# A change to a kernel

A Trainium2 kernel in raw Bass. Each change is traced through the code before it is run; then its result is given, and at the end why.

## The inputs

From the reference program:

~~~python
D_MODEL = 1024
BATCH = 1
SEQ = 512
DEPTH = 2
GRID_W = 64
CTX_LEN = 256
HEAD_DIM = 64
GROUP_W = D_MODEL // 4
N_HEADS = GROUP_W // HEAD_DIM
N_KV_HEADS = N_HEADS // 2
GQ = N_HEADS // N_KV_HEADS
KV_W = N_KV_HEADS * HEAD_DIM
IN_W = 5 * GROUP_W + 2 * (GROUP_W + 2 * KV_W)
SHORT_CONV = 3
CONF_CONV = 31
WINDOW = 128
Q_BLOCK = 128
N_EXPERTS = 16
EXPERT_FF = D_MODEL
CAPACITY_FACTOR = 2
ROPE_THETA = 10000.0
EPS = 1e-6
DEPTH_2 = 1
ROPE_THETA_2 = 500000.0
D_FF = 2816
MLA_HEADS = 8
MLA_Q_RANK = 256
MLA_KV_RANK = 128
MLA_NOPE = 64
MLA_ROPE = 32
MLA_V = 64
MLA_WIDTH = MLA_HEADS * MLA_V
DIFF_HEADS = 4
DIFF_HEAD_DIM = 64
DIFF_ROT = DIFF_HEAD_DIM // 4
DIFF_WIDTH = DIFF_HEADS * 2 * DIFF_HEAD_DIM
IN_SPLITS = (MLA_Q_RANK, MLA_KV_RANK, MLA_ROPE, DIFF_WIDTH, DIFF_WIDTH, DIFF_WIDTH, D_MODEL, D_MODEL)
IN_COLS = sum(IN_SPLITS)
_first_inputs = second_inputs
_narrow_inputs = second_inputs
_drawn_inputs = setup_inputs
def setup_inputs(seed=0):
    out = dict(first_inputs(seed))
    for name, value in second_inputs(seed + 1).items():
        if name != "x":
            out[name + "_2"] = value
    return out
def setup_inputs(seed=0):
    import zlib
    import numpy as np
    out = dict(_drawn_inputs(seed))
    spreads = {}
    factors = {'sink': 8.0,
     'q_norm_g': 8.0,
     'k_norm_g': 8.0,
     'diff_lam_q2_2': 7.208,
     'diff_lam_k2_2': 7.208}
    for name, (base, spread) in spreads.items():
        noise = np.random.default_rng([zlib.crc32(name.encode()), seed]).standard_normal(out[name].shape)
        drawn = base * np.exp(spread * noise) if base else spread * noise
        out[name] = __import__('jax').numpy.asarray(drawn.astype(out[name].dtype))
    for name, factor in factors.items():
        out[name] = (out[name] * factor).astype(out[name].dtype)
    return out
~~~

## The kernel

This version passes the check below. Parts that the changes do not touch are left out, as marked.

~~~python
from contextlib import ExitStack
import numpy as np
import concourse.bass as bass
from concourse import mybir
F32 = mybir.dt.float32
U32 = mybir.dt.uint32
I32 = mybir.dt.int32
F32R = mybir.dt.float32r
BF16 = mybir.dt.bfloat16
ALU = mybir.AluOpType
ACT = mybir.ActivationFunctionType
AX = mybir.AxisListType
P = 128
D = 1024
KD = D // P
SEQ = 512
# ... lines 17 to 19 left out
NTOK = SEQ + CTX
LAYERS = 2
# ... lines 22 to 25 left out
EXPERTS = 16
# ... lines 27 to 31 left out
BANKS = 8
# ... lines 33 to 37 left out
F_CHUNKS = D_FF // P
# ... lines 39 to 41 left out
L_QK = NOPE + ROT
LATENT = Q_RANK + KV_RANK + ROT
D_HEADS, D_ROT = 4, 16
D_W = D_HEADS * 2 * HD
GATES = LATENT + 3 * D_W
THETA = 500000.0
# ... lines 48 to 53 stand in the diff
        self.signals = dict(signals or {})
        for b, n in enumerate(bank_uses):
            if n:
                self.signals[f"bank{b}"] = n
        self.units = list(units)
# ... lines 59 to 61 left out
    def at(self, signal, n):
        return self.base.get(signal, 0) + n
def place_stages(stages):
    total = {}
    unit = 0
# ... lines 67 to 69 left out
        stage.first_unit = unit
# ... lines 71 to 84 left out
class Steps:
    def __init__(self, eng, sem):
        self.eng, self.sem, self.n, self.turns = eng, sem, 0, 0
    def __call__(self, ins):
        ins.then_inc(self.sem, 1)
        self.n += 1
        self.eng.wait_ge(self.sem, self.turns + self.n)
    def later(self, ins):
        ins.then_inc(self.sem, 1)
# ... lines 94 to 101 left out
def block_one_stages(a):
    stages = []
    def weight_unit(source, cols):
        lo, hi = cols
        def load(slot):
# ... lines 107 to 123 stand in the diff
        parts = 2 if l == 0 else 1
        groups = n_chunks * parts
        spans = [(0, 512), (512, 1024), (1024, CONV_COLS)]
        units = []
        for lo, hi in spans:
            g = (hi // P) * parts - 1
            units.append((weight_unit(a["w_in"][l], (lo, hi)), (g % BANKS, g // BANKS)))
        stages.append(Stage("conv_in", l, bank_uses=[(groups - b + BANKS - 1) // BANKS for b in range(BANKS)],
                            units=units, parts=parts))
        last_pair = ((all_tiles - 1) % 3 * 2, (all_tiles - 1) // 3)
        stages.append(Stage(
            "qkv", l, bank_uses=[2, 0, 2, 0, 2, 0, all_tiles, all_tiles],
            signals=dict(head_sums=all_tiles, head_roots=all_tiles, qk_ready=all_tiles),
            units=[(weight_unit(a["w_in"][l], (CONV_COLS + 512 * j, CONV_COLS + 512 * j + 512)), last_pair)
                   for j in range(2)]))
        units = heads_of(l)
# ... lines 140 to 143 left out
        stages.append(Stage(
            "attend", l, bank_uses=[n_units // 2, 0, n_units // 2, 0, n_units, sum(wide), groups, groups],
            signals=dict(neg_max=n_units, sink_exp=sinks),
# ... lines 147 to 158 left out
        stages.append(Stage("route", l, bank_uses=[1, 1, 1 if l == 0 else 0, 1],
                            signals=dict(logit_exp=1, affinity=1, ranked=1), tiles=tiles))
        uses = [EXPERTS + 1, EXPERTS + 1, EXPERTS, 2 * EXPERTS, EXPERTS, 2 * EXPERTS, EXPERTS, EXPERTS]
        stages.append(Stage("experts", l, bank_uses=uses, repeat_units=6 * EXPERTS,
                            signals=dict(gathered0=8 * EXPERTS + 16, gathered1=8 * EXPERTS + 16, scattered=16 * EXPERTS, y_free=EXPERTS + 2,
# ... lines 164 to 167 left out
def block_two_stages(a):
    def unit(source, rows, cols):
        (r0, r1), (c0, c1) = rows, cols
        k = (r1 - r0) // P
        def load(slot):
            out = slot[:, 0:k * (c1 - c0)].rearrange("p (k n) -> p k n", k=k)
            return out, source[r0:r1, c0:c1].rearrange("(k p) n -> p k n", p=P)
        return load
    def gain_norm(gain, turned=True, split=False):
        st = norm_stage("norm" if turned else "norm_rows", 0, range(ST), row=0, scale=0, shift=None, store=False)
# ... lines 178 to 184 left out
    def ffn(which):
        units = []
# ... lines 187 to 191 left out
        up = Stage("ffn_up", which, bank_uses=[len(range(b // 2, F_CHUNKS, 4)) for b in range(BANKS)],
                   signals=dict(w_high=2 * F_CHUNKS, w_split=2 * F_CHUNKS), units=units)
        units = []
# ... lines 195 to 198 left out
        down = Stage("ffn_down", which, bank_uses=[1] * BANKS, units=units,
                     signals=dict(down_read=F_CHUNKS - 1, w_high=F_CHUNKS, w_split=F_CHUNKS))
# ... lines 201 to 203 left out
    for half in range(2):
        c = 4 * half + 3
        cols = (512 * half, 512 * half + 512)
# ... lines 207 to 212 left out
    return [
# ... lines 214 to 224 left out
        Stage("attend_two", bank_uses=[n_units // 2] * 4 + [groups // 2] * 4,
              signals=dict(neg_max=n_units, y_sum=4 * D_HEADS, y_root=4 * D_HEADS, y_rows=groups)),
        Stage("merge", bank_uses=[KD // 2] * BANKS,
              signals=dict(merged=KD, w_high=3 * KD, w_split=3 * KD, rows_high=2 * KD, rows_split=2 * KD), units=merge_units),
# ... lines 229 to 238 left out
def norm_stage(name, layer, tiles, row, scale, shift, store):
# ... lines 240 to 244 left out
    signals = dict(rows_loaded=32 if shift is not None else 16, mean_root=len(tiles), h_ready=len(tiles))
# ... lines 246 to 248 left out
    return Stage(name, layer, bank_uses=uses, signals=signals, tiles=tiles, row=row, scale=scale, shift=shift, store=store)
def two_blocks_kernel(nc, a, out, stages):
    with ExitStack() as ctx:
        def sb(name, shape, dtype=F32):
            return ctx.enter_context(nc.sbuf_tensor(name, shape, dtype))
# ... lines 254 to 257 left out
        sem = Semaphores()
        mods_rows = [nc.dram_tensor(f"mods_rows{l}", [2, 6 * D], F32).ap() for l in range(LAYERS)]
        h_rows = [nc.dram_tensor(f"h_rows{l}", [NTOK, D], F32).ap() for l in range(LAYERS)]
        moe_rows = [nc.dram_tensor(f"moe_rows{l}", [NTOK, D], F32).ap() for l in range(LAYERS)]
        bank = ctx.enter_context(nc.psum_tensor("bank", [P, BANKS, BANK], F32))
        slots_at = (nc.sbuf_base + 31) // 32 * 32
        slots = sb("slots", [P, SLOTS, SLOT])
        X_at = (nc.sbuf_base + 31) // 32 * 32
        X = sb("X", [P, ST + CT, D])
        HT_at = (nc.sbuf_base + 31) // 32 * 32
        HT = sb("HT", [P, KD, NTOK])
        ident = sb("ident", [P, P])
        band = sb("band", [P, 2, P])
        mean_of = sb("mean_of", [P, P])
        rope_cos = sb("rope_cos", [P, ST, HD])
        rope_sin = sb("rope_sin", [P, ST, HD])
        head_gain = sb("head_gain", [P, LAYERS, 6, HD])
        conv_a_w = sb("conv_a_w", [P, LAYERS, 2, TAPS_A])
        conv_b_w = sb("conv_b_w", [P, LAYERS, 2, TAPS_B])
# ... lines 277 to 283 stand in the diff
        done_mark = sb("done_mark", [P, 4])
        arena_at = (nc.sbuf_base + 31) // 32 * 32
        arena = sb("arena", [P, 20800])
        def rounded(name, base, first, *shape):
            return nc.alloc_sbuf_tensor_at(name, [P, *shape], F32R, offset=base + 4 * first)
        low_slots = rounded("low_slots", slots_at, 0, SLOTS, KD, 512)
        at = [0]
        def carve_rounded(name, *shape):
            first = at[0]
            at[0] += int(np.prod(shape))
            assert at[0] <= arena.shape[1], at[0]
            return rounded(name, arena_at, first, *shape)
        def carve(*shape):
# ... lines 297 to 300 left out
            if len(shape) == 2:
                return v.rearrange("p (a b) -> p a b", a=shape[0])
            if len(shape) == 3:
                return v.rearrange("p (a b c) -> p a b c", a=shape[0], b=shape[1])
# ... lines 305 to 309 left out
        conv_a_gate = carve(2, NTOK)
        V = carve(ST + CT, 2 * P)
        h_tok = carve(2, D)
        mod = carve(2, D)
        probs = carve(2, NTOK)
# ... lines 315 to 324 stand in the diff
        squares = probsT[:, 0, 0:6 * HD]
        y_tok = mod.rearrange("p a b -> p (a b)")[:, 0:4 * P].rearrange("p (a b) -> p a b", a=2)
        u_sq = sig
        u_rstd = mod.rearrange("p a b -> p (a b)")[:, 0:NTOK]
        NS = CAP_X + CAP_C
        at[0] = 2 * LEN_A + 2 * LEN_B
# ... lines 331 to 345 left out
        at[0] = 0
# ... lines 347 to 355 left out
        at[0] = at_y
# ... lines 357 to 360 left out
        at[0] = at_y
        qk_diff = carve(2, 2 * D_W)
        at[0] = 0
# ... lines 364 to 371 left out
        at[0] = 0
# ... lines 373 to 390 left out
        zeros = squares2
# ... lines 392 to 397 left out
        def at_bank(stage, b, use):
            return stage.at(f"bank{b}", use + 1)
        def pe_may_fill(pe, stage, b, use):
            if isinstance(use, int) and stage.at(f"bank{b}", use) == 0:
                return
            pe.wait_ge(sem[f"free{b}"], stage.at(f"bank{b}", use))
        def slot_of(unit):
            return slots[:, unit % SLOTS, :]
# ... lines 406 to 418 left out
        def pe_wait_unit(pe, unit):
            pe.wait_ge(sem[f"loaded{unit % SLOTS}"], 16 * (unit // SLOTS + 1))
# ... lines 421 to 424 left out
        def tile_cols(t):
            return slice(t * P, t * P + P)
        block = ctx.enter_context(nc.Block())
        @block.sync
        def _(sp):
            readers = []
            def load(unit, out_in):
                out_, in_ = out_in
                if unit >= SLOTS:
# ... lines 434 to 440 stand in the diff
                    load(unit, make(slot_of(unit)))
                    if isinstance(b, int):
                        readers.append((sem[f"full{b}"], at_bank(stage, b, use)))
                    else:
                        readers.append((sem[b], stage.at(b, use + 1)))
                if stage.name != "experts":
                    continue
                l, first = stage.layer, stage.first_unit
                mats = (a["w_gate"], a["w_up"], a["w_gate"], a["w_up"], a["w_down"], a["w_down"])
                def part(expert, j):
                    half = j // 2 if j < 4 else j - 4
                    source = mats[j][l]
                    if isinstance(expert, int):
                        source = source[expert]
                    else:
                        source = source[bass.ds(expert, 1), :, :].rearrange("a d f -> (a d) f")
# ... lines 457 to 459 left out
                def load_half(expert, u, half):
                    slot = slot_of(first + u).rearrange("p (k n) -> p k n", k=KD)
# ... lines 462 to 465 left out
                for u in range(SLOTS):
                    name, value = readers[first + u - SLOTS]
                    sp.wait_ge(name, value)
# ... lines 469 to 471 left out
                def rest_of_pair(pair, last):
                    for u in range(SLOTS, 12 if last else 12 + SLOTS):
                        sp.wait_ge(sem["half_read"], stage.at("half_read", u - SLOTS + 1) + pair * 12)
                        load_half(2 * pair + u // 6, u, 0)
                        b, use = reader(2 * pair + (u - SLOTS) // 6, (u - SLOTS) % 6)
                        sp.wait_ge(sem[f"full{b}"], at_bank(stage, b, use))
# ... lines 478 to 487 left out
        def _(pe):
            def product(out_, pairs, signal=None):
                for n, (lhsT, rhs) in enumerate(pairs):
                    mm = pe.matmul(out_, lhsT, rhs, start=(n == 0), stop=(n == len(pairs) - 1))
                if signal is not None:
# ... lines 493 to 504 stand in the diff
                    for half in range(2):
                        b = 2 * (i % 4) + half
                        pe_may_fill(pe, st, b, i // 4)
                        for c in range(4):
                            k = 4 * half + c
                            mm = pe.transpose(bank[:, b, tile_cols(c)], h_tok[:, i % 2, tile_cols(k)], ident[:, :])
                        mm.then_inc(sem[f"full{b}"], 1)
            def conv_in(st):
                parts = st.facts["parts"]
                for c in range(CONV_COLS // P):
                    unit = st.first_unit + c // 4
                    pe_wait_unit(pe, unit)
# ... lines 517 to 524 left out
            def qkv(st):
                def turned(i):
                    pe.wait_ge(sem["qk_ready"], st.at("qk_ready", i + 1))
                    keys_only = st.layer == 1 and i >= ST
                    for kind in range(2):
                        pe_may_fill(pe, st, 6 + kind, i)
                        for c in ([2] if keys_only else range(3)):
                            mm = pe.transpose(bank[:, 6 + kind, tile_cols(c)],
                                              qk_tok[:, i % 2, tile_cols(3 * kind + c)], ident[:, :])
                        mm.then_inc(sem[f"full{6 + kind}"], 1)
                for i in range(ST + CT):
# ... lines 536 to 538 left out
                    for j in range(2):
                        pe_wait_unit(pe, st.first_unit + j)
# ... lines 541 to 546 left out
            def attend(st):
# ... lines 548 to 567 left out
                def turn_probs(i):
# ... lines 569 to 572 left out
                    for c in range(min(n, 4)):
                        mm = pe.transpose(bank[:, 4, tile_cols(c)], probs[:, i % 2, tile_cols(c)], ident[:, :])
                    mm.then_inc(sem["full4"], 1)
                    if wide[i]:
                        pe_may_fill(pe, st, 5, sum(wide[:i]))
                        for c in range(4, n):
                            mm = pe.transpose(bank[:, 5, tile_cols(c - 4)], probs[:, i % 2, tile_cols(c)], ident[:, :])
                        mm.then_inc(sem["full5"], 1)
# ... lines 581 to 592 left out
                def turn_y(g):
                    pe.wait_ge(sem["free6"], at_bank(st, 6, g))
                    pe_may_fill(pe, st, 7, g)
                    for c in range(2):
                        mm = pe.transpose(bank[:, 7, tile_cols(c)], y_tok[:, g % 2, tile_cols(c)], ident[:, :])
                    mm.then_inc(sem["full7"], 1)
# ... lines 599 to 618 left out
            def w_out(st):
                for i in range(st.facts["tiles"]):
                    b = 2 * (i % 4)
                    pe_may_fill(pe, st, b, i // 4)
                    for j in range(2):
                        pe_wait_unit(pe, st.first_unit + j)
# ... lines 625 to 627 left out
            def route(st):
# ... lines 629 to 636 left out
                for t in range(ST):
                    mm = pe.transpose(bank[0:EXPERTS, 1, tile_cols(t)], aff[:, t, :], ident[:, :])
                mm.then_inc(sem["full1"], 1)
                if tiles > ST:
                    pe_may_fill(pe, st, 2, 0)
                    for t in range(CT):
                        mm = pe.transpose(bank[0:EXPERTS, 2, tile_cols(t)], aff[:, ST + t, :], ident[:, :])
                    mm.then_inc(sem["full2"], 1)
# ... lines 645 to 650 left out
            def experts(st):
                n = NS if st.facts["tiles"] > ST else CAP_X
                first = st.first_unit
                def turn_rows(e, half, turn):
                    pe.wait_ge(sem[f"gathered{half}"], st.at(f"gathered{half}", 16) + turn * 16)
                    for b in range(2):
                        pe_may_fill(pe, st, b, e)
                        for c in range(4):
                            mm = pe.matmul(bank[:, b, c * n:(c + 1) * n], xs[0:n, half, tile_cols(4 * b + c)],
                                           ident[0:n, 0:n], start=True, stop=True)
                        mm.then_inc(sem[f"full{b}"], 1)
                def by_halves(out_, pair, q, x_high, x_low, signal, act_of=None):
                    high, low = w_high[q % 3], low_of(first + q)
                    for half in range(2):
# ... lines 665 to 668 left out
                        for k in range(4 * half, 4 * half + 4):
                            for m, (x, w) in enumerate(((x_high, high), (x_high, low), (x_low, high))):
                                mm = pe.matmul(out_, x[:, k, 0:n], w[:, k, :],
                                               start=(k == 0 and m == 0), stop=(k == KD - 1 and m == 2))
                        mm.then_inc(signal if half else sem["half_read"], 1)
                def turn_act(e, half):
# ... lines 675 to 679 left out
                    mm.then_inc(sem[f"full{b}"], 1)
# ... lines 681 to 712 left out
            def ffn_down(st):
                for k in range(F_CHUNKS):
                    pe.wait_ge(sem["w_split"], st.at("w_split", k + 1))
                    w_parts = (down_high[:, k % SPLIT_RING, :], low_flat(st.first_unit + k // 4)[:, k % 4 * D:k % 4 * D + D])
                    for b in range(BANKS):
# ... lines 718 to 720 left out
                        for m, (x, part) in enumerate(((ffnT_high[:, k % SPLIT_RING, tile_cols(t)], 0),
                                                       (ffnT_high[:, k % SPLIT_RING, tile_cols(t)], 1),
                                                       (ffnT_low[:, k, tile_cols(t)], 0))):
                            mm = pe.matmul(bank[:, b, :], x, w_parts[part][:, 512 * half:512 * half + 512],
                                           start=(k == 0 and m == 0), stop=(k == F_CHUNKS - 1 and m == 2))
                        if k == F_CHUNKS - 1:
                            mm.then_inc(sem[f"full{b}"], 1)
                    if k < F_CHUNKS - 1:
                        mm.then_inc(sem["down_read"], 1)
            def latent_in(st):
                pe_wait_unit(pe, st.first_unit)
                w = slot_of(st.first_unit)[:, 0:KD * LATENT].rearrange("p (k n) -> p k n", k=KD)
                def turned(i):
# ... lines 734 to 736 left out
                    for c in range(3):
                        mm = pe.transpose(bank[:, b, tile_cols(c)], z_lat[:, i % 2, tile_cols(c)], ident[:, :])
                    mm.then_inc(sem[f"full{b}"], 1)
                for i in range(ST):
                    b = i % 2
                    pe_may_fill(pe, st, b, i // 2)
                    product(bank[:, b, 0:LATENT], [(HT[:, k, tile_cols(i)], w[:, k, :]) for k in range(KD)], sem[f"full{b}"])
# ... lines 744 to 746 left out
            def latent_qk(st):
                pe_wait_unit(pe, st.first_unit)
                pe_wait_unit(pe, st.first_unit + 1)
# ... lines 750 to 752 left out
                def turned(i):
                    for n, (rows, name) in enumerate(((q_rows, "q_rows"), (k_rows, "k_rows"))):
                        pe.wait_ge(sem[name], st.at(name, i + 1))
                        for half in range(2):
                            b = 4 + 2 * n + half
                            pe_may_fill(pe, st, b, i)
                            for c in range(4):
                                h = 4 * half + c
                                mm = pe.transpose(bank[0:L_QK, b, tile_cols(c)], rows[:, i % 2, h * L_QK:(h + 1) * L_QK], ident[:, :])
                            mm.then_inc(sem[f"full{b}"], 1)
# ... lines 763 to 774 left out
            def diff_in(st):
                def turned(i):
                    pe.wait_ge(sem["qk_rows"], st.at("qk_rows", i + 1))
                    for n in range(2):
                        pe_may_fill(pe, st, 4 + n, i)
                        for c in range(4):
                            mm = pe.transpose(bank[:, 4 + n, tile_cols(c)], qk_diff[:, i % 2, tile_cols(4 * n + c)], ident[:, :])
                        mm.then_inc(sem[f"full{4 + n}"], 1)
                for i in range(ST):
                    for j in range(3):
                        if j != 1:
                            pe_may_fill(pe, st, j, i)
                        pe_wait_unit(pe, st.first_unit + j)
# ... lines 788 to 793 left out
            def attend_two(st):
# ... lines 795 to 807 left out
                def turn_probs(i):
# ... lines 809 to 811 left out
                    for c in range(qt + 1):
                        mm = pe.transpose(bank[:, b, tile_cols(c)], probs2[:, i % 2, tile_cols(c)], ident[:, :])
                    mm.then_inc(sem[f"full{b}"], 1)
# ... lines 815 to 840 left out
            def merge(st):
                for c in range(KD):
                    b, cols = 4 * (c % 2), tile_cols(c % 4)
                    unit = st.first_unit + 3 * (c // 4)
                    for n, (m, source, ks) in enumerate(((1, 0, range(KD)), (0, 1, range(KD // 2)),
# ... lines 846 to 848 left out
                        if c == 0 and n < 2:
                            pe.wait_ge(sem["rows_split"], st.at("rows_split", KD * (source + 1)))
# ... lines 851 to 858 left out
            def project(st):
                for i in range(ST):
                    b = 2 * i
                    pe_may_fill(pe, st, b, 0)
                    for j in range(2):
                        pe_wait_unit(pe, st.first_unit + j)
# ... lines 865 to 867 left out
            programs = dict(ada=ada, norm=norm, conv_in=conv_in, qkv=qkv, attend=attend, conv_out=conv_out,
# ... lines 869 to 871 left out
            for st in stages:
                if st.name in programs and st.name != "ada":
                    enter(pe, st)
                if st.name in programs:
                    programs[st.name](st)
        @block.scalar
        def _(act):
            step = Steps(act, sem["scalar_steps"])
# ... lines 880 to 887 stand in the diff
                    step(act.activation(junk[:, :], X[:, t, :], ACT.Square, accum_out=small[:, i:i + 1]))
                    act.activation(small[:, 8 + i:9 + i], small[:, i:i + 1], ACT.Sqrt, bias=eps[:, :],
                                   scale=1.0 / D).then_inc(sem["mean_root"], 1)
                for i, t in enumerate(tiles):
                    b = 2 * (i % 4)
# ... lines 893 to 902 left out
            def conv_in(st):
                parts = st.facts["parts"]
                for c in range(CONV_COLS // P):
# ... lines 906 to 908 left out
                    for part in range(parts):
# ... lines 910 to 913 left out
                        act.wait_ge(sem[f"full{b}"], at_bank(st, b, g // BANKS))
# ... lines 915 to 982 left out
            def conv_out(st):
                n = NTOK if st.layer == 0 else SEQ
                for c in range(2):
# ... lines 986 to 989 left out
                    act.activation(u_sq[:, c, 0:n], HT[:, 2 + c, 0:n], ACT.Square).then_inc(sem["squared"], 1)
# ... lines 991 to 1066 left out
            def ffn_up(st):
                def split(g):
# ... lines 1069 to 1071 left out
                    if g >= SPLIT_RING:
                        act.wait_ge(sem[f"full{g % BANKS}"], at_bank(st, g % BANKS, g // BANKS - 1))
# ... lines 1074 to 1077 left out
                for c in range(F_CHUNKS):
# ... lines 1079 to 1086 left out
                    act.activation(ffn_gate[:, c % 2, :], bank[:, b, :], ACT.Silu).then_inc(sem[f"free{b}"], 1)
# ... lines 1088 to 1096 left out
            def latent_in(st):
                def take(i):
                    b = 2 + i % 2
                    act.wait_ge(sem[f"full{b}"], at_bank(st, b, i // 2))
                    for c in range(3):
                        ins = act.activation(latentT[:, c, tile_cols(i)], bank[:, b, tile_cols(c)], ACT.Copy,
                                             scale=latent_gain[:, c:c + 1])
                    ins.then_inc(sem[f"free{b}"], 1)
# ... lines 1105 to 1171 left out
            def merge(st):
# ... lines 1173 to 1182 left out
                def rows(source, x):
                    for k in range(KD):
                        act.activation(mergeT_high[source][:, k, :], x[:, k, 0:SEQ], ACT.Copy).then_inc(sem["rows_high"], 1)
# ... lines 1186 to 1213 left out
        def _(dve):
            step = Steps(dve, sem["vector_steps"])
            flat_bank = bank[:, :, :].rearrange("p b n -> p (b n)")
            def per_row(column, n, m):
                return column.unsqueeze(2).broadcast_to([P, n, m])
            def init(st):
                dve.memset(mean_of[:, :], 1.0 / (D // 4))
                dve.memset(conv_a_in[:, :, :], 0.0)
# ... lines 1222 to 1240 stand in the diff
                def take(i):
                    if st.facts.get("split"):
                        for half in range(2):
                            b = 2 * (i % 4) + half
                            cols = tile_cols(tiles[i])
                            dve.wait_ge(sem["h_high"], st.at("h_high", 2 * i + half + 1))
                            dve.tensor_tensor(hT_low[half][:, :, cols], bank[:, b, :].rearrange("p (k n) -> p k n", k=4),
                                              hT_high[:, 4 * half:4 * half + 4, cols].bitcast(F32), ALU.subtract)\
# ... lines 1249 to 1254 left out
                dve.wait_ge(sem["rows_loaded"], st.at("rows_loaded", 32 if shift is not None else 16))
                for i, t in enumerate(tiles):
# ... lines 1257 to 1264 left out
                    ins = dve.scalar_tensor_tensor(h, X[:, t, :], small[:, 16 + i:17 + i], mod[:, 0, :], ALU.mult, ALU.mult)
                    if shift is not None:
                        step(ins)
                        ins = dve.tensor_tensor(h, h, mod[:, 1, :], ALU.add)
                    ins.then_inc(sem["h_ready"], 1)
# ... lines 1270 to 1300 left out
            def qkv(st):
                l = st.layer
                for i in range(ST + CT):
# ... lines 1304 to 1312 left out
                    dve.tensor_reduce(small[:, h0:6], sq, AX.X, ALU.add).then_inc(sem["head_sums"], 1)
# ... lines 1314 to 1332 left out
                    for kind in range(2):
# ... lines 1334 to 1337 left out
                        for cols, q in pieces:
# ... lines 1339 to 1342 left out
                            if i < ST:
                                ins = dve.tensor_tensor(dst, view(rope_a, "p (g j d) -> p g j d"),
                                                        view(rope_b, "p (g j d) -> p g j d"), ALU.add)
                            else:
                                ins = dve.tensor_copy(dst, view(z_tok[:, i % 2, :], "p (g j d) -> p g j d"))
                    ins.then_inc(sem["qk_ready"], 1)
# ... lines 1349 to 1403 left out
            def conv_out(st):
                n = NTOK if st.layer == 0 else SEQ
                dve.wait_ge(sem["full0"], at_bank(st, 0, 0))
                for c in range(2):
                    ins = dve.tensor_tensor(HT[:, 2 + c, 0:n], HT[:, 2 + c, 0:n], flat_bank[:, 0:n], ALU.subtract)
                    ins.then_inc(sem["centered" if c == 0 else "free0"], 1)
# ... lines 1410 to 1414 left out
            def w_out(st):
                dve.wait_ge(sem["rows_loaded"], st.at("rows_loaded", 32))
# ... lines 1417 to 1423 left out
            def route(st):
# ... lines 1425 to 1456 left out
                ins.then_inc(sem["ranked"], 1)
# ... lines 1458 to 1520 left out
                dve.wait_ge(sem["rows_loaded"], st.at("rows_loaded", 32))
# ... lines 1522 to 1527 left out
            def norm_rows(st):
                dve.wait_ge(sem["rows_loaded"], st.at("rows_loaded", 16))
# ... lines 1530 to 1534 left out
            def angles(st):
                dve.wait_ge(sem["tables_loaded"], st.at("tables_loaded", 16 * 5))
                step(dve.tensor_tensor(lam_in[:, 0:2, :], lam_in[:, 0:2, :], lam_in[:, 2:4, :], ALU.mult))
                dve.tensor_reduce(lam[:, 0:2], lam_in[:, 0:2, :], AX.X, ALU.add).then_inc(sem["lam_sum"], 1)
# ... lines 1539 to 1558 left out
                ins.then_inc(sem["angles"], 1)
# ... lines 1560 to 1581 left out
            def ffn_down(st):
# ... lines 1583 to 1588 left out
                for half in range(2):
                    for t in range(ST):
# ... lines 1591 to 1593 left out
                        dve.scalar_tensor_tensor(v, bank[:, b, :], 0.5, v, ALU.mult, ALU.add).then_inc(sem[f"free{b}"], 1)
# ... lines 1595 to 1654 left out
            def attend_two(st):
# ... lines 1656 to 1668 left out
                def rows_of_y(g):
# ... lines 1670 to 1681 left out
                    else:
# ... lines 1683 to 1687 left out
                        dve.tensor_reduce(small[:, 62 + g % 2:63 + g % 2], squares2[:, :], AX.X, ALU.add).then_inc(sem["y_sum"], 1)
# ... lines 1689 to 1703 left out
            def merge(st):
                def split(c, m):
                    unit, turn = st.first_unit + 3 * (c // 4) + m, merge_turn(c, m)
                    cols = tile_cols(c % 4)
# ... lines 1708 to 1710 left out
                def rows(source, x):
                    for k in range(KD):
                        dve.wait_ge(sem["rows_high"], st.at("rows_high", KD * source + k + 1))
                        dve.tensor_tensor(mergeT_low[source][:, k, 0:SEQ], x[:, k, 0:SEQ],
                                          mergeT_high[source][:, k, :].bitcast(F32), ALU.subtract).then_inc(sem["rows_split"], 1)
# ... lines 1716 to 1720 left out
                for c in range(KD):
# ... lines 1722 to 1734 left out
                    dve.tensor_tensor(out_, out_, gates[:, 1, :], ALU.add).then_inc(sem["merged"], 1)
# ... lines 1736 to 1741 left out
            programs = dict(init=init, ada=ada, norm=norm, conv_in=conv_in, qkv=qkv, attend=attend, conv_out=conv_out,
# ... lines 1743 to 1748 left out
                    programs[st.name](st)
                elif st.number:
                    dve.wait_ge(sem["vector_finished"], st.number)
                dve.memset(done_mark[:, 1:2], 0.0).then_inc(sem["vector_finished"], 1)
        @block.gpsimd
# ... lines 1754 to 1759 stand in the diff
                for n, (row, comp) in enumerate(rows):
# ... lines 1761 to 1768 stand in the diff
                        (head_gain, a["head_gain"]), (conv_a_w, a["conv_a_w"]), (conv_b_w, a["conv_b_w"]),
                        (conv_vec, a["conv_vec"]), (sink, a["sink"]), (router, a["router_w"]))
                    for dst, src in constants:
                        pool.dma_start(dst[tuple([slice(None)] * len(dst.shape))], src).then_inc(sem["constants"], 16)
                    for lo, hi, src in ((0, ST, a["x"]), (ST, ST + CT, a["ctx"])):
# ... lines 1774 to 1781 stand in the diff
                    load_mods(st, [(row, st.facts["scale"]), (row, st.facts["shift"])])
                if st.facts["store"]:
                    for i, t in enumerate(tiles):
                        pool.wait_ge(sem["h_ready"], st.at("h_ready", i + 1))
                        pool.dma_start(h_rows[st.layer][t * P:(t + 1) * P, :], h_tok[:, i % 2, :])\
# ... lines 1787 to 1789 left out
                elif st.facts["shift"] is None:
                    pool.dma_start(mod[:, 0, :], a[st.facts["gain"]].partition_broadcast(P)).then_inc(sem["rows_loaded"], 16)
                pool.wait_ge(sem["rows_loaded"], st.at("rows_loaded", st.signals["rows_loaded"]))
# ... lines 1793 to 1820 left out
            def qkv(st):
                if st.layer:
                    return
                for l in range(LAYERS):
                    for t in range(ST + CT if l == 0 else ST):
                        pool.dma_start(moe_rows[l][t * P:(t + 1) * P, :].rearrange("p (a b) -> p a b", b=P),
                                       zeros[:, :].unsqueeze(1).broadcast_to([P, KD, P])).then_inc(sem["moe_cleared"], 16)
                pool.wait_ge(sem["moe_cleared"], 16 * (ST + CT + ST))
            def w_out(st):
                load_mods(st, [(0, 2), (1, 2)])
                pool.wait_ge(sem["rows_loaded"], st.at("rows_loaded", 32))
            def experts(st):
# ... lines 1833 to 1845 left out
                with pool.Fori(0, EXPERTS // 2) as pair:
                    step.begin_loop(pair, 8)
                    for h in range(2):
# ... lines 1849 to 1858 left out
                        pool.indirect_dma_start(sums, bass.IndirectOffsetOnAxis(ap=tail[0:n, 3:4], axis=0),
                                                y_rows[0:n, h, :], None, compute_op=ALU.add).then_inc(sem["scattered"], 16)
                        pool.wait_ge(sem["scattered"], st.at("scattered", 16) + e * 16)
                        pool.tensor_tensor(done_mark[:, 2:3], eps[:, :], eps[:, :], ALU.add).then_inc(sem["y_free"], 1)
# ... lines 1863 to 1866 left out
            def combine(st):
                load_mods(st, [(0, 5), (1, 5)])
                for i in range(st.facts["tiles"]):
# ... lines 1870 to 1872 left out
                    pool.dma_start(h_tok[:, q, :], moe_rows[st.layer][i * P:(i + 1) * P, :]).then_inc(sem[f"moe_rows{q}"], 16)
                pool.wait_ge(sem["rows_loaded"], st.at("rows_loaded", 32))
# ... lines 1875 to 1886 left out
def rope_tables():
    quarter = HD // 4
    inv = np.float32(10000.0) ** (-np.arange(quarter, dtype=np.float32) / np.float32(quarter))
    row = np.repeat(np.arange(SEQ // GRID_W), GRID_W).astype(np.float32)
    col = (np.arange(SEQ) % GRID_W).astype(np.float32)
    ar, ac = row[:, None] * inv, col[:, None] * inv
    ang = np.concatenate([ar, ar, ac, ac], axis=-1)
    sign = np.repeat(np.array([-1, 1, -1, 1], np.float32), quarter)
    return np.cos(ang), np.sin(ang) * sign
def host_arrays(i):
    def tiles(v):
        return np.ascontiguousarray(v.reshape(ST, P, -1).transpose(1, 0, 2))
# ... lines 1899 to 1904 stand in the diff
    pair = np.stack([i["c"].reshape(D), i["c_ctx"]])
    gains = np.concatenate([np.repeat(i["q_norm_g"][:, None], 4, 1), np.repeat(i["k_norm_g"][:, None], 2, 1)], 1)
    host = dict(
        x=i["x"][0], ctx=i["ctx"][0], c_pair=np.ascontiguousarray(pair.reshape(2, KD, P).transpose(2, 1, 0)),
        ident=np.eye(P, dtype=np.float32), band=band, rope_cos=tiles(cos), rope_sin=tiles(sin),
        head_gain=np.ascontiguousarray(np.broadcast_to(gains[None], (P, LAYERS, 6, HD))),
        conv_a_w=by_channel(i["conv_a_w"].transpose(0, 2, 1)), conv_b_w=by_channel(i["conv_b_w"].transpose(0, 2, 1)),
# ... lines 1912 to 1920 stand in the diff
    def rows(v):
        return np.ascontiguousarray(np.broadcast_to(v[None], (P, *v.shape)))
    host.update(
        freq=rows(inv), lam_2=rows(lams), subln_2=rows(i["diff_subln_2"][0]),
        positions_2=np.ascontiguousarray(i["positions_2"].reshape(ST, P).T),
        latent_gain=np.ascontiguousarray(np.concatenate([i["mla_q_norm_2"][0], i["mla_kv_norm_2"][0]]).reshape(3, P).T),
        w_proj_2=np.concatenate([i["w_proj_mla_2"][0], i["w_proj_diff_2"][0]]), final_g=i["final_g"],
# ... lines 1928 to 1951 left out
~~~

## The check

Each version is built for the chip and then run in the instruction-level simulator with its race detector on. The run must end, and the outputs must be finite and agree with the reference within bounds. A version can fail by a data race, a semaphore race, a deadlock, NaN or inf, wrong values, a read of memory that it has not written, or a refusal by the build. The simulator fills memory that was never written with NaN and refuses most reads of bytes that still belong to an earlier tile.

## Change 1, to the kernel above

~~~diff
--- before.py
+++ after.py
@@ -48,6 +48,7 @@
 ANGLES = ROT // 2 + D_ROT // 2
 LAM_INIT = 0.2
 ROUND = 12582912.0
+THIRDS = 3
 class Stage:
     def __init__(self, name, layer=0, bank_uses=(), signals=None, units=(), repeat_units=0, **facts):
         self.name, self.layer, self.facts = name, layer, facts
@@ -107,17 +108,21 @@
             out = slot.rearrange("p (k n) -> p k n", k=KD)[:, :, 0:hi - lo]
             return out, source[:, lo:hi].rearrange("(k p) n -> p k n", p=P)
         return load
+    def ada_unit(source, third, pair):
+        def load(slot):
+            rows = source[2 * P * pair:2 * P * pair + 2 * P, 2 * D * third:2 * D * third + 2 * D]
+            return slot.rearrange("p (k n) -> p k n", k=2), rows.rearrange("(k p) n -> p k n", p=P)
+        return load
     for l in range(LAYERS):
         tiles = ST + CT if l == 0 else ST
         all_tiles = ST + CT
-        n_ada = 6 * D // 512
         if l:
             stages.append(Stage("angles", signals=dict(tables_loaded=16 * 5, angles=1, sines=1, lam_sum=1, lam_exp=1)))
         stages.append(Stage(
-            "ada", l, bank_uses=[(n_ada - b + BANKS - 1) // BANKS for b in range(BANKS)],
-            signals=dict(rows_loaded=32, mods_rows=1, mods_stored=16),
-            units=[(weight_unit(a["ada_w"][l], (512 * n, 512 * n + 512)), (n % BANKS, n // BANKS))
-                   for n in range(n_ada)]))
+            "ada", l, bank_uses=[1] * THIRDS,
+            signals=dict(rows_loaded=32, mods_rows=1, mods_stored=64, ada_read=4 * THIRDS),
+            units=[(ada_unit(a["ada_w"][l], third, pair), ("ada_read", 4 * third + pair))
+                   for third in range(THIRDS) for pair in range(KD // 2)]))
         for first, last, row in ((0, ST, 0), (ST, ST + CT, 1)):
             stages.append(norm_stage("norm", l, range(first, last), row=row, scale=1, shift=0, store=False))
         n_chunks = CONV_COLS // P
@@ -277,7 +282,7 @@
         conv_vec = sb("conv_vec", [P, 3, LAYERS, 2])
         sink = sb("sink", [P, LAYERS, HEADS])
         router = sb("router", [P, LAYERS, KD, EXPERTS])
-        silu_c = sb("silu_c", [P, KD, 2])
+        silu_c = sb("silu_c", [P, KD, 32])
         eps = sb("eps", [P, 1])
         junk = sb("junk", [P, D], BF16)
         small = sb("small", [P, 96])
@@ -315,10 +320,11 @@
         probsT = carve(2, NTOK)
         at_moe = at[0]
         QKT = carve(6, NTOK)
-        ada_bias = arena[:, at_moe - 6 * D:at_moe]
-        norm_gain = QKT.rearrange("p a b -> p (a b)")[:, 0:2 * D].rearrange("p (a b) -> p a b", a=2)
+        ada_bias = arena[:, at_moe - THIRDS * 512:at_moe].rearrange("p (a b) -> p a b", a=THIRDS)
+        norm_gain = QKT.rearrange("p a b -> p (a b)")[:, 0:512]
         sig = h_tok.rearrange("p a b -> p (a b)")[:, 0:2 * NTOK].rearrange("p (a b) -> p a b", a=2)
         z_tok = sig
+        ada_rows = HT[:, :, :].rearrange("p k n -> p (k n)")[:, 0:THIRDS * 512].rearrange("p (a b) -> p a b", a=THIRDS)
         tap_out = h_tok.rearrange("p a b -> p (a b)")[:, 0:3 * SEQ].rearrange("p (a b) -> p a b", a=3)
         qk_tok = mod.rearrange("p a b -> p (a b)")[:, 0:2 * NTOK].rearrange("p (a b) -> p a b", a=2)
         rope_a, rope_b = probs[:, 0, :], probs[:, 1, :]
@@ -434,7 +440,8 @@
                     name, value = readers[unit - SLOTS]
                     sp.wait_ge(name, value)
                 sp.dma_start(out_, in_).then_inc(sem[f"loaded{unit % SLOTS}"], 16)
-            sp.dma_start(silu_c[:, :, :], a["c_pair"]).then_inc(sem["c_loaded"], 16)
+            sp.wait_ge(sem["gpsimd_steps"], 1)
+            sp.dma_start(silu_c[:, :, 0:2], a["c_pair"]).then_inc(sem["c_loaded"], 16)
             for stage in stages:
                 for j, (make, (b, use)) in enumerate(stage.units):
                     unit = stage.first_unit + j
@@ -493,12 +500,19 @@
                     mm.then_inc(signal, 1)
             def ada(st):
                 pe.wait_ge(sem["silu_c"], 1)
-                for n in range(6 * D // 512):
-                    unit, b = st.first_unit + n, n % BANKS
-                    pe_wait_unit(pe, unit)
-                    pe_may_fill(pe, st, b, n // BANKS)
-                    w = slot_of(unit).rearrange("p (k n) -> p k n", k=KD)
-                    product(bank[0:2, b, :], [(silu_c[:, k, :], w[:, k, :]) for k in range(KD)], sem[f"full{b}"])
+                for third in range(THIRDS):
+                    for pair in range(KD // 2):
+                        unit = st.first_unit + KD // 2 * third + pair
+                        pe_wait_unit(pe, unit)
+                        if pair == 0:
+                            pe_may_fill(pe, st, third, 0)
+                        w = slot_of(unit).rearrange("p (k n) -> p k n", k=2)
+                        for kk in range(2):
+                            k = 2 * pair + kk
+                            for j in range(4):
+                                mm = pe.matmul(bank[32 * j:32 * j + 32, third, :], silu_c[:, k, :], w[:, kk, 512 * j:512 * j + 512],
+                                               start=(k == 0), stop=(k == KD - 1))
+                        mm.then_inc(sem["ada_read"], 1)
             def norm(st):
                 for i, t in enumerate(st.facts["tiles"]):
                     pe.wait_ge(sem["h_ready"], st.at("h_ready", i + 1))
@@ -880,8 +894,8 @@
             flat_bank = bank[:, :, :].rearrange("p b n -> p (b n)")
             def init(st):
                 act.wait_ge(sem["c_loaded"], 16)
-                act.wait_ge(sem["gpsimd_steps"], 1)
-                act.activation(silu_c[:, :, :], silu_c[:, :, :], ACT.Silu).then_inc(sem["silu_c"], 1)
+                act.wait_ge(sem["gpsimd_steps"], 2)
+                act.activation(silu_c[:, :, 0:2], silu_c[:, :, 0:2], ACT.Silu).then_inc(sem["silu_c"], 1)
             def norm(st):
                 tiles = st.facts["tiles"]
                 for i, t in enumerate(tiles):
@@ -1222,19 +1236,16 @@
                 dve.memset(conv_b_in[:, :, :], 0.0)
             def ada(st):
                 l = st.layer
-                rows = HT[:, :, :].rearrange("p k n -> p (k n)")
                 dve.wait_ge(sem["rows_loaded"], st.at("rows_loaded", 32))
-                for n in range(6 * D // 512):
-                    b = n % BANKS
-                    cols = slice(512 * n, 512 * n + 512)
-                    dve.wait_ge(sem[f"full{b}"], at_bank(st, b, n // BANKS))
-                    dve.tensor_tensor(rows[0:2, cols], bank[0:2, b, :], ada_bias[0:2, cols], ALU.add)\
-                       .then_inc(sem[f"free{b}"], 1)
-                for b in range(BANKS):
-                    dve.wait_ge(sem[f"free{b}"], st.at(f"bank{b}", st.signals[f"bank{b}"]))
-                for n, comp in enumerate((1, 4)):
-                    v = rows[0:2, comp * D:comp * D + D]
-                    ins = dve.scalar_tensor_tensor(v, v, 1.0, norm_gain[0:2, n, :], ALU.add, ALU.mult)
+                for third in range(THIRDS):
+                    dve.wait_ge(sem["ada_read"], st.at("ada_read", KD // 2 * (third + 1)))
+                    dve.tensor_tensor(ada_rows[:, third, :], bank[:, third, :], ada_bias[:, third, :], ALU.add)\
+                       .then_inc(sem[f"free{third}"], 1)
+                for lo, third in ((64, 0), (0, 2)):
+                    dve.wait_ge(sem[f"free{third}"], at_bank(st, third, 0))
+                    v = ada_rows[lo:lo + 64, third, :]
+                    ins = dve.scalar_tensor_tensor(v, v, 1.0, norm_gain[lo:lo + 64, :], ALU.add, ALU.mult)
+                dve.wait_ge(sem["free1"], at_bank(st, 1, 0))
                 ins.then_inc(sem["mods_rows"], 1)
             def norm(st):
                 tiles, shift = st.facts["tiles"], st.facts["shift"]
@@ -1754,6 +1765,7 @@
         def _(pool):
             step = Steps(pool, sem["gpsimd_steps"])
             def init(st):
+                step(pool.memset(silu_c[:, :, :], 0.0))
                 step(pool.memset(eps[:, :], EPS))
                 step(pool.memset(zeros[:, :], 0.0))
             def load_mods(st, rows):
@@ -1761,8 +1773,8 @@
                     pool.dma_start(mod[:, n, :], mods_rows[st.layer][row, comp * D:comp * D + D].partition_broadcast(P))\
                         .then_inc(sem["rows_loaded"], 16)
             def ada(st):
-                pool.dma_start(ada_bias[0:2, :], a["ada_b"][st.layer]).then_inc(sem["rows_loaded"], 16)
-                pool.dma_start(norm_gain[0:2, :, :], a["norm_gains"][st.layer]).then_inc(sem["rows_loaded"], 16)
+                pool.dma_start(ada_bias, a["ada_b"][st.layer]).then_inc(sem["rows_loaded"], 16)
+                pool.dma_start(norm_gain, a["norm_gains"][st.layer]).then_inc(sem["rows_loaded"], 16)
                 if st.layer == 0:
                     constants = (
                         (ident, a["ident"]), (band, a["band"]), (rope_cos, a["rope_cos"]), (rope_sin, a["rope_sin"]),
@@ -1774,8 +1786,10 @@
                         pool.dma_start(X[:, lo:hi, :], src.rearrange("(t p) d -> p t d", p=P)).then_inc(sem["constants"], 16)
                     pool.wait_ge(sem["constants"], 16 * (len(constants) + 2))
                 pool.wait_ge(sem["mods_rows"], st.at("mods_rows", 1))
-                pool.dma_start(mods_rows[st.layer], HT[0:2, :, :].rearrange("p k n -> p (k n)")).then_inc(sem["mods_stored"], 16)
-                pool.wait_ge(sem["mods_stored"], st.at("mods_stored", 16))
+                by_column = mods_rows[st.layer].rearrange("r (a j n) -> j r a n", a=THIRDS, j=4)
+                for j in range(4):
+                    pool.dma_start(by_column[j], ada_rows[32 * j:32 * j + 2, :, :]).then_inc(sem["mods_stored"], 16)
+                pool.wait_ge(sem["mods_stored"], st.at("mods_stored", 64))
             def norm(st):
                 tiles, row = st.facts["tiles"], st.facts["row"]
                 if st.facts["shift"] is not None:
@@ -1899,6 +1913,10 @@
     def by_channel(v):
         v = v.reshape(LAYERS, 2, P, *v.shape[2:])
         return np.ascontiguousarray(np.moveaxis(v, 2, 0))
+    def column_rows(v):
+        out = np.zeros((LAYERS, 4, 32, *v.shape[2:]), np.float32)
+        out[:, :, 0:2] = v[:, :, None]
+        return out.reshape(LAYERS, P, *v.shape[2:])
     cos, sin = rope_tables()
     j, q = np.arange(P)[None, :], np.arange(P)[:, None]
     band = np.stack([np.where(j >= q, 0.0, MASKED), np.where(j <= q, 0.0, MASKED)], 1).astype(np.float32)
@@ -1912,9 +1930,8 @@
         conv_vec=np.ascontiguousarray(np.stack([by_channel(i[n]) for n in ("conv_b_b", "conv_ln_g", "conv_ln_b")], 1)),
         sink=np.ascontiguousarray(np.broadcast_to(i["sink"][None], (P, LAYERS, HEADS))),
         router_w=np.ascontiguousarray(i["router_w"].reshape(LAYERS, KD, P, EXPERTS).transpose(2, 0, 1, 3)),
-        ada_b=np.ascontiguousarray(np.broadcast_to(i["ada_b"][:, None], (LAYERS, 2, 6 * D))),
-        norm_gains=np.ascontiguousarray(np.broadcast_to(
-            np.stack([i["norm1_g"], i["norm2_g"]], 1)[:, None], (LAYERS, 2, 2, D))))
+        ada_b=column_rows(i["ada_b"].reshape(LAYERS, THIRDS, 4, 512).transpose(0, 2, 1, 3)),
+        norm_gains=column_rows(np.concatenate([i["norm2_g"].reshape(LAYERS, 2, 512), i["norm1_g"].reshape(LAYERS, 2, 512)], 1)))
     inv = np.concatenate([np.power(np.float32(THETA), np.float32(-2.0) * np.arange(r // 2, dtype=np.float32) / np.float32(r))
                           for r in (ROT, D_ROT)]).astype(np.float32)
     lams = np.stack([i[f"diff_lam_{n}_2"][0] for n in ("q1", "q2", "k1", "k2")])
~~~

### Trace

**1. The diff, hunk by hunk.**
- `THIRDS = 3` is a new constant.
- `ada_unit` is a new loader: 256 weight rows by 2048 columns per unit. The `ada` stage now has `bank_uses=[1] * THIRDS`, `mods_stored=64`, `ada_read=12`, and readers named `"ada_read"`.
- `silu_c` grows from [P, 8, 2] to [P, 8, 32].
- `ada_bias` becomes [P, 3, 512] ending at `at_moe`; `norm_gain` becomes the first 512 columns of `QKT`; `ada_rows` names the first 1536 columns of `HT`.
- SP waits `gpsimd_steps` 1, then loads `silu_c[:, :, 0:2]`.
- PE `ada` issues column-tiled matmuls into banks 0 to 2 and increments `ada_read`.
- ACT `init` waits `gpsimd_steps` 2 and applies Silu to columns 0:2.
- DVE `ada` waits `ada_read`, increments `free0..2`, then applies the gains to two half tiles.
- Pool `init` adds a memset; Pool `ada` loads the new layouts and stores four DMAs.
- Host: `column_rows`, `ada_b`, `norm_gains`.

**2. Units and slots.** A unit holds 2·2048 = 4096 elements, the same as `KD`·512. The count is 3·4 = 12, equal to the old 6·1024/512 = 12, so unit numbering is unchanged. The reader of unit (third, pair) waits `stage.at("ada_read", 4*third+pair+1)`. PE increments once per pair: pair (0,0) gives 1, (1,2) gives 7, (2,3) gives 12. The increment is on the last of eight matmuls, and the Trainium skill's tensor-engine page states that matmuls complete in program order. Slot reuse closes.

**3. `silu_c` startup.** Is there a read of unwritten columns? Pool's first step is `step(pool.memset(silu_c[:, :, :], 0.0))`, SP waits 1 before its DMA, ACT waits `c_loaded` 16 and `gpsimd_steps` 2 (which now covers `eps`), and PE waits `silu_c` 1. Columns 2 to 31 hold zeros. Pool waits for nobody before that memset, so no cycle arises here.

**4. Matmul legality and accumulation.** Output `bank[32*j:32*j + 32, third, :]` has M = 32, K = 128 and 512 fp32 columns: one bank, one quadrant each. Do four open groups in one bank clear one another with `start=(k == 0)`? The skill's PSUM page says the zero region is bank × written quadrants, and groups in different quadrants are independent. Start partitions 0, 32, 64, 96 are all allowed column tiles. All 128 partitions of each bank are written before DVE reads `bank[:, third, :]`, which waits `ada_read` 4, 8, 12. Closed.

**5. Column mapping.** Partition 32j+r, third a, column n holds modulation column 2048a + 512j + n. Component 1 (columns 1024 to 2047) is a = 0, j = 2, 3: partitions 64 to 127. Component 4 (4096 to 5119) is a = 2, j = 0, 1: partitions 0 to 63. The code loops `((64, 0), (0, 2))`. `norm_gains` puts norm2 at j = 0, 1 and norm1 at j = 2, 3, which fits. The store view `"r (a j n) -> j r a n"` gives [2, 3, 512] per j, matching `ada_rows[32*j:32*j + 2, :, :]`. Four DMAs give 64. Both SBUF inputs of the gain step start in the same quadrant. Values are right.

**6. `mods_rows` signal.** `ins.then_inc` attaches to the third-2 gain instruction, while the `free1` wait is emitted after it. Can the store overtake the third-1 add? DVE waits `free2` before that gain, and the third-2 add comes after the third-1 add on the strict-FIFO queue. The removed code likewise signalled only on its second gain instruction, but that alone proves nothing. The skill describes VectorE as one streaming pipe behind a FIFO, which gives no way for the older add to finish after a younger one whose completion was awaited. This is a weak residual doubt at most.

**7. Bank accounting.** `bank_uses=[1] * THIRDS` registers `bank0`, `bank1`, `bank2` as one use each, since `Stage` sets `self.signals[f"bank{b}"] = n`. That one base serves two semaphores: `at_bank` returns `stage.at(f"bank{b}", use + 1)`, and it is used with both `full{b}` and `free{b}`. Who increments each in `ada`?
- `free{third}`: DVE, `.then_inc(sem[f"free{third}"], 1)`, once. This agrees.
- `full{third}`: the removed `product(..., sem[f"full{b}"])` did it. The new code has only `mm.then_inc(sem["ada_read"], 1)`. No printed line increments `full0..2` for this use.

**8. Following the shortfall in layer 0.** After `ada`: free0 = 1, full0 = 0, and the base of bank0 for the next stage is 1.
- First norm, tile 0: PE's `pe_may_fill(pe, st, 0, 0)` waits free0 ≥ 1 and passes. `mm.then_inc(sem[f"full{b}"], 1)` makes full0 = 1. A consumer waiting by `at_bank(st, 0, 0)` needs 2. Four tiles with `b = 2 * (i % 4)` use bank 0 once, so full0 stays 1 in this norm.
- The second norm's PE fill of bank 0 needs free0 ≥ 2, which only the first norm's consumer supplies.

The norm's own consumer waits are among the left-out lines. A printed one settles the matter: in `conv_in`, ACT does `act.wait_ge(sem[f"full{b}"], at_bank(st, b, g // BANKS))`. On bank 0, PE's running total is one below that base-derived value at every use. PE cannot supply the missing increment by running one use ahead, because `pe_may_fill` holds the next fill of that bank until the current use has been freed. Banks 1 and 2 have the same deficit.

**9. Could something unseen make it up?** `place_stages` and `enter` are partly left out and unchanged. With the old code each `ada` use incremented both semaphores, so a hidden compensation there would have broken the passing version. PE also skips `enter` for `ada`.

**10. Weighing.** The mapping, PSUM groups, startup order and slot reuse all hold. The `mods_rows` placement is a faint possibility. The missing `full0..2` increments are certain on every schedule: the first consumer after `ada` that waits on `full0` by `at_bank` is expected to stall, then PE on `free0`, and the remaining engines behind them. The forecast is a hang early in layer 0, right after the modulation rows are stored.

Verdict before the run: it deadlocks (chance of passing: 4 in 100).

### Result

The version deadlocked.

~~~text
DeadlockException: Deadlock detected!
simulate(): machine quiescent with 44 timeline(s) still parked — deadlock:
  core 0 I-10163: parked on SemWait { wait: SyncWait { sync_type: semaphore, id: 120, ant_name: Some("full0"), wait_mode: sem_ge_imm, wait_value: Some(2), wait_reg: None }, receive_overhead_ns: 8 }
  core 0 I-106: parked on SemWait { wait: SyncWait { sync_type: semaphore, id: 107, ant_name: Some("full7"), wait_mode: sem_ge_imm, wait_value: Some(2), wait_reg: None }, receive_overhead_ns: 0 }
  core 0 I-12863: parked on SemWait { wait: SyncWait { sync_type: semaphore, id: 118, ant_name: Some("full1"), wait_mode: sem_ge_imm, wait_value: Some(2), wait_reg: None }, receive_overhead_ns: 7 }
  core 0 I-17193: parked on SemWait { wait: SyncWait { sync_type: semaphore, id: 122, ant_name: Some("scalar_finished"), wait_mode: sem_ge_imm, wait_value: Some(3), wait_reg: None }, receive_overhead_ns: 8 }
[cut]
~~~

## Trying a fix

Steps 7 and 8 found this fault. The parked wait on `full0` for 2 is the first use after `ada`, base 1 plus 1; `full1` likewise. No `full0..2` increment comes from `ada`. `full7` at 2 is likely only stalled behind them; the message is cut.

~~~diff
--- before.py
+++ after.py
@@ -121,6 +121,6 @@
         stages.append(Stage(
             "ada", l, bank_uses=[1] * THIRDS,
-            signals=dict(rows_loaded=32, mods_rows=1, mods_stored=64, ada_read=4 * THIRDS),
-            units=[(ada_unit(a["ada_w"][l], third, pair), ("ada_read", 4 * third + pair))
+            signals=dict(rows_loaded=32, mods_rows=1, mods_stored=64, ada_read=3 * THIRDS),
+            units=[(ada_unit(a["ada_w"][l], third, pair), ("ada_read", 3 * third + pair) if pair < 3 else (third, 0))
                    for third in range(THIRDS) for pair in range(KD // 2)]))
         for first, last, row in ((0, ST, 0), (ST, ST + CT, 1)):
@@ -513,5 +513,5 @@
                                 mm = pe.matmul(bank[32 * j:32 * j + 32, third, :], silu_c[:, k, :], w[:, kk, 512 * j:512 * j + 512],
                                                start=(k == 0), stop=(k == KD - 1))
-                        mm.then_inc(sem["ada_read"], 1)
+                        mm.then_inc(sem["ada_read"] if pair < 3 else sem[f"full{third}"], 1)
             def norm(st):
                 for i, t in enumerate(st.facts["tiles"]):
@@ -1239,5 +1239,5 @@
                 dve.wait_ge(sem["rows_loaded"], st.at("rows_loaded", 32))
                 for third in range(THIRDS):
-                    dve.wait_ge(sem["ada_read"], st.at("ada_read", KD // 2 * (third + 1)))
+                    dve.wait_ge(sem[f"full{third}"], at_bank(st, third, 0))
                     dve.tensor_tensor(ada_rows[:, third, :], bank[:, third, :], ada_bias[:, third, :], ALU.add)\
                        .then_inc(sem[f"free{third}"], 1)
~~~

The last matmul of each third now raises `full{third}` once, matching its bank use; the other three pairs raise `ada_read`, nine per layer. SP's readers follow: values 1 to 3, 4 to 6 and 7 to 9, and the bank signal for each fourth pair. DVE waits for the finished bank. Each matmul still carries one increment. What remains is a fault hidden behind the stall, such as the late `free1` wait or all-partition arena loads in layer 1. Chance of passing: 86 in 100.

The patched version passed the check.

The run confirms that the patch cures the fault in the simulator; it was not run on a chip. No overlap is given up, because DVE still waits for the same last matmul of each third. The forecast's "Each matmul still carries one increment" is false: of the eight matmuls of a pair only the last carries one. The late `free1` wait stayed and brought no failure; moving it was not tried.

## Why change 1 failed

The rule comes from the code: every declared bank use needs one increment of `full{b}` and one of `free{b}`, because `stage.at(f"bank{b}", use + 1)` gives the value for waits on both. Before the change, `product(..., sem[f"full{b}"])` paid the first and DVE's add the second, once per use. A chip would hang too, because the same semaphore never reaches its value.

The trace in hindsight. The verdict and its reason were right. Steps 7 and 8 decided it, and both hold.

Step 8 could not see the norm consumer's wait, which is left out, and leaned on `conv_in`; with a wait on `full0` parked at the first use after `ada`, the stall is likely already in the first norm. Step 9 reasoned about unseen `place_stages` and `enter` lines; the result bears it out.

The patched version keeps the column tiling, row mapping, `silu_c` startup and unit numbering, so those closures hold in the simulator. It also keeps the `free1` wait after the second gain and signals `mods_rows` on that gain, so its pass bears out step 6 there; the chip is not run.

To carry over. When a rewritten stage replaces its completion signal, check that every bank use it still declares increments both the full and the free semaphore, because later waits take their values from that one declared count.
